# A change to a kernel

A Trainium2 kernel in Tile. Each change is traced through the code before it is run; then its result is given, and at the end why.

## The inputs

From the reference program:

~~~python
D_MODEL = 2048
BATCH = 1
SEQ = 256
DEPTH = 1
ATTN_HEADS = 8
HEAD_DIM = 128
ATTN_WIDTH = ATTN_HEADS * HEAD_DIM
CONV_WIDTH = D_MODEL // 2
CONV_K = 3
MOBA_BLOCK = 256
MOBA_TOP_K = 3
QUERY_CHUNK = 64
D_FF = 4 * D_MODEL
PLE_DIM = 256
RMS_EPS = 1e-6
IN_SIZES = (ATTN_WIDTH, ATTN_WIDTH, ATTN_WIDTH, CONV_WIDTH, CONV_WIDTH, CONV_WIDTH, D_MODEL, D_MODEL)
IN_COLS = sum(IN_SIZES)
kernel_name = 'hybrid_moba_shortconv_block'
_drawn_inputs = setup_inputs
def setup_inputs(seed: int = 0) -> dict:
    key = jax.random.key(seed)
    ks = jax.random.split(key, 16)
    f32 = jnp.float32
    def nrm(k, shape, scale):
        return jax.random.normal(k, shape, f32) * scale
    def gain(k, shape):
        return 1.0 + 0.05 * jax.random.normal(k, shape, f32)
    return {
        'x': nrm(ks[0], (BATCH, SEQ, D_MODEL), 1.0),
        'p': nrm(ks[1], (DEPTH, BATCH, SEQ, PLE_DIM), 1.0),
        'g_mix': gain(ks[2], (DEPTH, D_MODEL)),
        'w_in': nrm(ks[3], (DEPTH, D_MODEL, IN_COLS), D_MODEL ** -0.5),
        'g_q': gain(ks[4], (DEPTH, HEAD_DIM)),
        'g_k': gain(ks[5], (DEPTH, HEAD_DIM)),
        'w_conv': nrm(ks[6], (DEPTH, CONV_K, CONV_WIDTH), CONV_K ** -0.5),
        'w_attn_out': nrm(ks[7], (DEPTH, ATTN_WIDTH, D_MODEL), ATTN_WIDTH ** -0.5),
        'w_conv_out': nrm(ks[8], (DEPTH, CONV_WIDTH, D_MODEL), CONV_WIDTH ** -0.5),
        'w_o': nrm(ks[9], (DEPTH, D_MODEL, D_MODEL), D_MODEL ** -0.5),
        'g_mlp': gain(ks[10], (DEPTH, D_MODEL)),
        'w_up': nrm(ks[11], (DEPTH, D_MODEL, D_FF), D_MODEL ** -0.5),
        'w_down': nrm(ks[12], (DEPTH, D_FF, D_MODEL), D_FF ** -0.5),
        'g_ple': gain(ks[13], (DEPTH, D_MODEL)),
        'w_ple_gate': nrm(ks[14], (DEPTH, D_MODEL, D_MODEL), D_MODEL ** -0.5),
        'w_ple_proj': nrm(ks[15], (DEPTH, PLE_DIM, D_MODEL), PLE_DIM ** -0.5),
    }
def setup_inputs(seed=0):
    import zlib
    import numpy as np
    out = dict(_drawn_inputs(seed))
    spreads = {}
    factors = {'g_q': 8.0, 'g_k': 8.0, 'g_ple': 23.076}
    for name, (base, spread) in spreads.items():
        noise = np.random.default_rng([zlib.crc32(name.encode()), seed]).standard_normal(out[name].shape)
        drawn = base * np.exp(spread * noise) if base else spread * noise
        out[name] = __import__('jax').numpy.asarray(drawn.astype(out[name].dtype))
    for name, factor in factors.items():
        out[name] = (out[name] * factor).astype(out[name].dtype)
    return out
~~~

## The kernel

This version passes the check below. Parts that the changes do not touch are left out, as marked.

~~~python
from contextlib import ExitStack
import concourse.bass as bass
import concourse.tile as tile
from concourse import mybir
from concourse.masks import make_causal_mask, make_identity
from concourse._compat import with_exitstack
F32 = mybir.dt.float32
F32R = mybir.dt.float32r
BF16 = mybir.dt.bfloat16
AF = mybir.ActivationFunctionType
ALU = mybir.AluOpType
AX = mybir.AxisListType
PSUM = bass.MemoryType.PSUM
N_SLOT = 44
N_PART = 8
P = 128
S = 256
D = 2048
NT = S // P
HEADS = 8
HD = 128
CW = 512
KU = 4
UNIT = 2048
HALF = UNIT // 2
EPS = 1e-6
SCALE = HD ** -0.5
MASKED = -3.0e38
G_MIX, G_MLP, G_PLE, G_Q, G_K, W_CONV = 0, 16, 32, 48, 49, 50
N_VEC = W_CONV + 24
@with_exitstack
def hybrid_block_kernel(ctx: ExitStack, tc: tile.TileContext, ins: dict, out: bass.AP):
    nc = tc.nc
    const = ctx.enter_context(tc.tile_pool(name="const", bufs=1))
    wp = ctx.enter_context(tc.tile_pool(name="wp", bufs=N_PART))
    bp = ctx.enter_context(tc.tile_pool(name="bp", bufs=N_SLOT))
    sm = ctx.enter_context(tc.tile_pool(name="sm", bufs=2))
    pp = ctx.enter_context(tc.tile_pool(name="pp", bufs=1, space=PSUM))
    dram = ctx.enter_context(tc.tile_pool(name="dram", bufs=1, space=bass.MemoryType.DRAM))
    def slot(shape, dtype, name):
        return bp.tile(shape, dtype, tag="slot", name=name)
    banks = {"acc": [0, 1, 2, 3, 4, 5], "tr": [6, 7]}
    def psum(kind, shape, name):
        i = banks[kind].pop(0)
        banks[kind].append(i)
        return pp.tile(shape, F32, tag=f"b{i}", name=name)
    def bank(name):
        return psum("acc", [P, CW], name)
    ordered = [False]
    last_split = {}
    def behind(ins):
        prev = last_split[ins.ins.engine]
        order = mybir.DependencyInfo(mybir.DependencyClass.NoSync, mybir.DependencyReason.DATA)
        tc.add_manual_dep(ins.ins, prev, order, reason="behind")
    def inorder(ins):
        return tc.keep_in_program_order(ins) if ordered[0] else ins
    def act(*args, **kw):
        return inorder(nc.scalar.activation(*args, **kw))
    def mm(*args, **kw):
        return inorder(nc.tensor.matmul(*args, **kw))
    ordered_loads = [True]
    def load(*args):
        dma = nc.sync.dma_start(*args)
        return tc.keep_in_program_order(dma) if ordered[0] or ordered_loads[0] else dma
    class vec_ops:
        def __getattr__(self, name):
            return lambda *args, **kw: inorder(getattr(nc.vector, name)(*args, **kw))
    dve = vec_ops()
    vec = const.tile([P, N_VEC], F32, name="vec")
    nc.scalar.dma_start(vec, ins["vec"])
    zero = const.tile([P, CW], BF16, name="zero")
    dve.memset(zero, 0.0)
    idle = psum("tr", [P, CW], "idle")
    for _ in range(9):
        mm(idle, zero[:, :P], zero, start=True, stop=True)
    half = const.tile([P, 8], F32, name="half")
    dve.memset(half, -0.5)
    warm = const.tile([P, 8], F32, name="warm")
    act(warm, half, AF.Copy)
    ident = const.tile([P, P], F32, name="ident")
    make_identity(nc, ident)
    ones = const.tile([P, P], F32, name="ones")
# ... lines 83 to 87 left out
    def col(i):
        return vec[:, i:i + 1]
    def rsqrt_mean(dst, sumsq, n, k):
        dve.tensor_scalar(dst, sumsq, 1.0 / n, EPS, op0=ALU.mult, op1=ALU.add)
        nc.gpsimd.tensor_tensor(dst, dst, half[:, :k], op=ALU.pow)
    def high(hi, src):
        act(hi, src, AF.Copy)
    def low(lo, src, hi):
        dve.tensor_sub(lo, src, hi.bitcast(F32))
    def split(hi, lo, src, gain=None):
        if gain is None:
            pair = act(hi, src, AF.Copy), dve.tensor_sub(lo, src, hi.bitcast(F32))
            last_split.update((i.ins.engine, i.ins.name) for i in pair)
        else:
            act(hi, src, AF.Copy, scale=gain)
            dve.scalar_tensor_tensor(lo, src, gain, hi.bitcast(F32), op0=ALU.mult, op1=ALU.subtract)
    def xsplit(xs, k, src, gain=None, room=None):
        x = slot([P, 2, S], F32R, "x") if room is None else room
        split(x[:, 0, :], x[:, 1, :], src, gain)
        xs[k] = x
    pending = []
    def run_pending(n):
        for _ in range(min(n, len(pending))):
            pending.pop(0)()
    def split_half(raw, step=HALF, between=None):
        hi = wp.tile([P, HALF], F32R, tag="hi", name="w_hi")
        lo = wp.tile([P, HALF], F32R, tag="lo", name="w_lo")
        for i in range(0, HALF, step):
            if between:
                between(i // step)
            split(hi[:, i:i + step], lo[:, i:i + step], raw[:, i:i + step])
        return hi, lo
    def load_unit(w):
        raw = wp.tile([P, UNIT], F32, tag="raw", name="raw", bufs=4)
        load(raw, w)
        return [split_half(raw[:, h * HALF:(h + 1) * HALF]) for h in range(2)]
    def load_half(w):
        raw = wp.tile([P, HALF], F32, tag="raw", name="raw", bufs=4)
        load(raw, w)
        return split_half(raw)
    def load_rows(w):
        raw = wp.tile([P, UNIT], F32, tag="raw", name="raw", bufs=4)
        load(raw.rearrange("p (n f) -> p n f", n=4), w.rearrange("n p f -> p n f"))
        src = raw.rearrange("p (n k m) -> p k n m", n=4, k=KU)
        halves = []
        for h in range(2):
            hi = wp.tile([P, HALF], F32R, tag="hi", name="w_hi")
            lo = wp.tile([P, HALF], F32R, tag="lo", name="w_lo")
# ... lines 136 to 142 left out
        ps = [bank(f"ps_{name}_{t}") for t in range(NT)]
# ... lines 144 to 155 left out
    def qkv(c, loader=load_unit):
        return [lambda u=u: loader(ins["w_qkv"][c, u]) for u in range(4)]
    def tiles(wname, n, us=range(4)):
        w = ins[wname]
        return [lambda u=u: load_rows(w[n:n + 4, :, u * CW:(u + 1) * CW]) for u in us]
    def tile_of(wt, part, i):
        return wt[i // 8][part][:, (i % 8) * P:(i % 8 + 1) * P]
    def cols(wt, xs, name, at=0, nk=16, flush=None, ps=None):
        ps = bank(f"ps_{name}") if ps is None else ps
        def high(k):
            mm(ps, tile_of(wt, 0, at + k), xs[k].rearrange("p a s -> p (a s)"), start=k == 0, stop=k == nk - 1)
        for k in range(nk - 1):
            if k == flush:
                run_pending(len(pending))
            high(k)
        for k in range(nk):
            mm(ps[:, S:], tile_of(wt, 1, at + k), xs[k][:, 0, :], start=False, stop=False)
        high(nk - 1)
        return ps
    def summed(wt, xs, name, at=0, nk=16):
        ps = bank(f"ps_{name}")
        for k in range(nk):
            for part, i in ((0, 0), (0, 1), (1, 0)):
                mm(ps[:, :S], tile_of(wt, part, at + k), xs[k][:, i, :], start=(k, part, i) == (0, 0, 0), stop=k == nk - 1 and part == 1)
        return ps
    def total(dst, ps):
        act(dst, ps[:, S:], AF.Copy)
        dve.tensor_add(dst, ps[:, :S], dst)
    def temp(name):
        return sm.tile([P, S], F32, tag="temp", name=name, bufs=10)
    def square_sum(ss, i, src):
        if i == 0:
            act(ss, src, AF.Square)
        else:
            sq = slot([P, 2, S], F32, "sq")
            act(sq, src, AF.Square)
            dve.tensor_add(ss, ss, sq)
    def rstd_columns(ss, name, n=2):
        ps = psum("tr", [P, NT], f"ps_ss_{name}")
        for t in range(NT):
            for i in range(n):
                mm(ps[:, t:t + 1], ss[:, i, t * P:(t + 1) * P], ones[:, 0:1], start=i == 0, stop=i == n - 1)
        rstd = const.tile([P, NT], F32, name=f"rstd_{name}")
        rsqrt_mean(rstd, ps, D, NT)
        return rstd
    def one_part(ss):
        dve.tensor_add(ss[:, 0, :], ss[:, 0, :], ss[:, 1, :])
    def rstd_diag(rstd, name):
        diag = slot([P, NT, P], F32, f"diag_{name}")
        for t in range(NT):
            dve.tensor_scalar_mul(diag[:, t, :], ident, rstd[:, t:t + 1])
        return diag
    def rstd_rows(diag, name, tag="rstd_row"):
        ps = psum("tr", [P, S], f"ps_rstd_{name}")
        mm(ps, ones, diag.rearrange("p t s -> p (t s)"), start=True, stop=True)
        row = const.tile([P, S], F32, tag=tag, name=f"rstd_row_{name}")
        act(row, ps, AF.Copy)
        return row
    xT, st0, xraw = {}, {}, {}
    ss0 = slot([P, 2, S], F32, "ss0")
    def load_x(u, k=None):
        if u not in xraw:
            xraw[u] = slot([P, 2, S], F32, f"x_{u}")
        src = ins["xT"][u].rearrange("p (k s) -> p k s", s=S)
        if k is None:
            load(xraw[u], src)
        else:
            load(xraw[u][:, k, :], src[:, k, :])
    def first_chunks(chunks, names):
        ps = [[bank(f"ps_{name}_{t}") for t in range(NT)] for name in names]
        wt, raw = {}, {}
        ordered[0] = True
        def load_w(k, c):
            raw[k, c] = slot([P, CW], F32, "raw_first")
            load(raw[k, c], ins["w_qkv"][chunks[c], k // KU][:, k % KU * CW:(k % KU + 1) * CW])
        def product(c, k):
            hi, lo = (p[:, k % 2 * CW:(k % 2 + 1) * CW] for p in wt[c, k // 2])
            for i, w in ((0, hi), (0, lo), (1, hi)):
                for t in range(NT):
                    mm(ps[c][t], xT[k][:, i, t * P:(t + 1) * P], w, start=k == 0 and (i, w) == (0, hi), stop=k == 15 and i == 1)
        def parts(c, k):
            if k % 2 == 0:
                wt[c, k // 2] = tuple(wp.tile([P, HALF], F32R, tag=n, name=f"w_{n}") for n in ("hi", "lo"))
            return [p[:, k % 2 * CW:(k % 2 + 1) * CW] for p in wt[c, k // 2]]
        def load_k(k):
            if k == 0:
                load_w(0, 0)
                load_x(0, 0)
                load_w(0, 1)
                load_w(0, 2)
                load_x(0, 1)
            elif k < 16:
                for c in range(3):
                    load_w(k, c)
                if k % 2 == 1 and k < 15:
                    load_x(k // 2 + 1)
        for k in range(4):
            load_k(k)
        for k in range(16):
            load_k(k + 4)
            src, gain = xraw[k // 2][:, k % 2, :], col(G_MIX + k)
            x = xT[k] = slot([P, 2, S], F32R, "x")
            w = [parts(c, k) for c in range(3)]
            if k < 4:
                high(w[0][0], raw[k, 0])
# ... lines 261 to 284 left out
    def tokens(ps, name):
        parts = []
        for t in range(NT):
            raw = slot([P, CW], F32, f"{name}_{t}")
            act(raw, ps[t], AF.Copy, scale=st0["col"][:, t:t + 1])
            parts.append(raw)
        return parts
    def qk_evac(ps, name):
        parts = tokens(ps, name)
        ssq = sm.tile([P, NT, 4], F32, tag="ssqh", name=f"ssq_{name}")
        for t in range(NT):
            junk = sm.tile([P, HD], F32, tag="junk", name="junk", bufs=1)
            for h in range(4):
                act(junk, parts[t][:, h * HD:(h + 1) * HD], AF.Square, accum_out=ssq[:, t, h:h + 1])
        rinv = sm.tile([P, NT, 4, 1], F32, tag="rinvh", name=f"rinv_{name}")
        rsqrt_mean(rinv.rearrange("p t h o -> p (t h o)"), ssq.rearrange("p t h -> p (t h)"), HD, NT * 4)
        for t in range(NT):
            for h in range(4):
                x = parts[t][:, h * HD:(h + 1) * HD]
                dve.scalar_tensor_tensor(x, x, rinv[:, t, h, :], st0["gains"][:, name[0] == "k", :], op0=ALU.mult, op1=ALU.mult)
        rows_out = turned_room(f"turned_{name}")
        for t in range(NT):
            turn_out(rows_out[t * P:(t + 1) * P, :], parts[t])
        return rows_out
    def turn_out(dst, src, room=None):
        blocks = slot(src.shape, F32, "blocks") if room is None else room
        dve.transpose(blocks, src)
        nc.gpsimd.dma_start(dst, blocks if len(dst.shape) == 2 else blocks.rearrange("t (h c) -> t h c", c=S))
    def turn_in(dst, src):
        blocks = src.rearrange("(a i) (n b j) -> b i n a j", i=32, b=4, j=32)
        for b in range(4):
            nc.gpsimd.dma_start(dst[b * 32:(b + 1) * 32].rearrange("i n (a j) -> i n a j", j=32), blocks[b])
    def turned_room(name, tokens=S, columns=CW):
        return dram.tile([tokens, columns], F32, name=name)
    attnT, heads = {}, {}
    def head(h):
        c = h // 4
        o = (h % 4) * HD
        st = {}
        def fetch():
            st["qk"] = slot([P, 2, S], F32, f"qkT_{h}")
            for i, src in enumerate((qs[c], ks[c])):
                turn_in(st["qk"][:, i:i + 1, :], src[:, o:o + HD])
        def scores():
            if h % 4 < 3:
                heads[h + 1][0]()
            qk = st["qk"]
            ps = psum("tr", [P, 3, P], f"ps_s_{h}")
            mm(ps[:, 0, :], qk[:, 0, :P], qk[:, 1, :P], start=True, stop=True)
            mm(ps[:, 1:3, :], qk[:, 0, P:], qk[:, 1, :], start=True, stop=True)
            s = slot([P, 3, P], F32, f"s_{h}")
            dve.scalar_tensor_tensor(s, ps, SCALE, mask, op0=ALU.mult, op1=ALU.add)
            nmax = sm.tile([P, NT], F32, tag="nmax", name=f"nmax_{h}")
            den = sm.tile([P, NT], F32, tag="den", name=f"den_{h}")
            for t, part in enumerate((s[:, 0, :], s[:, 1:3, :].rearrange("p a b -> p (a b)"))):
                dve.tensor_reduce(nmax[:, t:t + 1], part, axis=AX.X, op=ALU.max, negate=True)
                act(part, part, AF.Exp, bias=nmax[:, t:t + 1], accum_out=den[:, t:t + 1])
            dve.reciprocal(den, den)
            dve.tensor_scalar_mul(s[:, 0, :], s[:, 0, :], den[:, 0:1])
            dve.tensor_scalar_mul(s[:, 1:3, :], s[:, 1:3, :], den[:, 1:2])
            out = turned_room(f"turned_p_{h}", P, 3 * P)
            turn_out(out, s.rearrange("p a b -> p (a b)"))
            st["pT"] = slot([P, 3, P], F32, f"pT_{h}")
            turn_in(st["pT"], out)
        def values():
            pT = st["pT"]
            ps = psum("tr", [P, S], f"ps_o_{h}")
            mm(ps, vs[c][0][:, o:o + HD], pT[:, 0:2, :], start=True, stop=False)
            mm(ps[:, P:], vs[c][1][:, o:o + HD], pT[:, 2, :], start=False, stop=True)
            xsplit(attnT, h, ps)
        heads[h] = fetch, scores, values
    for c in range(2):
# ... lines 357 to 368 left out
        heads[4 * c][0]()
        none = lambda: None
        if c == 0:
            pending.extend((none,) * 6 + (heads[0][1], none, none, none, heads[0][2], heads[1][1]))
            pending.extend((heads[2][1], none, none, heads[3][1], heads[1][2], none))
        else:
            for h in range(4, 8):
                pending.extend((heads[h][1], heads[h - 2][2], none))
            pending.extend((heads[6][2], lambda: conv(0), lambda: conv(1), heads[7][2], lambda: conv(2), lambda: conv(3)))
    convT, turned_c = {}, {}
    def conv(j):
        u, cb = (t[:, j % 2, :] for t in turned_c[j // 2])
        y = temp("y")
        behind(act(y, u, AF.Copy, scale=col(W_CONV + 16 + j)))
        for d, w in ((1, 8), (2, 0)):
            behind(dve.scalar_tensor_tensor(y[:, d:], u[:, :S - d], col(W_CONV + w + j), y[:, d:], op0=ALU.mult, op1=ALU.add))
        behind(dve.tensor_mul(y, y, cb))
        xsplit(convT, j, y)
    def turned_tiles(parts, name, room=None):
        out = dram.tile([2, S, S], F32, name=f"turned_{name}")
        for t in range(NT):
            turn_out(out[:, t * P:(t + 1) * P, :].rearrange("h t c -> t h c"), parts[t])
        halves = []
        for i in range(2):
            halves.append(slot([P, 2, S], F32, f"{name}_{i}") if room is None else room[:, 2 * i:2 * i + 2, :])
            turn_in(halves[i], out[i])
        return halves
    for q in range(2):
        u = tokens(rows(tiles("w_in", 8 + 4 * q), xT, f"cc_{q}"), f"u_{q}")
        ps = rows(tiles("w_in", 16 + 4 * q), xT, f"cx_{q}")
        for t in range(NT):
            dve.scalar_tensor_tensor(u[t], ps[t], st0["col"][:, t:t + 1], u[t], op0=ALU.mult, op1=ALU.mult)
        u = turned_tiles(u, f"uT_{q}", wp.tile([P, 4, S], F32, tag="t", name="uT", bufs=2))
        cb = tokens(rows(tiles("w_in", 4 * q), xT, f"cb_{q}"), f"cb_{q}")
        for i, pair in enumerate(zip(u, turned_tiles(cb, f"cbT_{q}"))):
            turned_c[2 * q + i] = pair
    pending.extend([none] * 10)
    for j in range(4, 8):
        pending.extend((lambda j=j: conv(j), none))
    def transposed(n, src, done):
        ps = psum("tr", [P, 2, S], f"tr_{n}")
        for i in range(2):
            o = (n + i) % 4 * P
            for t in range(NT):
                nc.tensor.transpose(ps[:, i, t * P:(t + 1) * P], src[t][:, o:o + P], ident)
        done(n, ps)
    mT, m_raw = {}, {}
    def split_m(n, src):
        room = wp.tile([P, 2, 2, S], F32R, tag="t", name="x_m", bufs=2) if n < 4 else None
        for i in range(2):
            xsplit(mT, n + i, src[i], room=None if room is None else room[:, i])
    def fetch_m(n, src):
        m_raw[n] = [temp(f"m_{n + i}") for i in range(2)]
        for i in range(2):
            o = (n + i) % 4 * P
            turn_in(m_raw[n][i].unsqueeze(1), src[:, o:o + P])
    for c in range(4):
        gates = []
        for i in range(2):
            ps = rows(tiles("w_in", 24 + 16 * i + 4 * c), xT, f"g{i}_{c}", pops=2)
            g = [slot([P, CW], F32, f"g{i}_{c}_{t}") for t in range(NT)]
            for t in range(NT):
                act(g[t], ps[t], AF.Sigmoid, scale=st0["col"][:, t:t + 1])
            gates.append(g)
        run_pending(len(pending))
        for i, xs in enumerate((attnT, convT)):
            ps = rows(tiles("w_branch", 4 * c, range(2 * i, 2 * i + 2)), xs, f"y{i}_{c}")
            for t in range(NT):
                dve.tensor_mul(gates[i][t], ps[t], gates[i][t])
        for t in range(NT):
            dve.tensor_add(gates[0][t], gates[0][t], gates[1][t])
        if c < 3:
            rows_out = turned_room(f"turned_m_{c}")
            for t in range(NT):
                turn_out(rows_out[t * P:(t + 1) * P, :], gates[0][t], gates[1][t])
            for n in (4 * c, 4 * c + 2):
                fetch_m(n, rows_out)
                pending.extend([lambda: None] * 3 + [lambda n=n: split_m(n, m_raw[n])])
        else:
            for n in (4 * c, 4 * c + 2):
                pending.append(lambda n=n, m=gates[0]: transposed(n, m, lambda n, ps: split_m(n, [ps[:, i, :] for i in range(2)])))
    r = {}
    def add_to_r(n, src):
        dst = r[n // 2][:, n % 2, :]
        for i in range(2):
            dve.tensor_add(dst, src[:, i * S:(i + 1) * S], dst)
    for u in range(8):
        r[u] = slot([P, 2, S], F32, f"r_{u}")
        load(r[u], ins["xT"][u].rearrange("p (k s) -> p k s", s=S))
    hT = {}
    ss1 = slot([P, 2, S], F32, "ss1")
    r_kept = [dram.tile([P, 2, S], F32, tag=f"r{u}", name=f"r_kept_{u}") for u in range(8)]
    for n in range(16):
        add_to_r(n, cols(load_unit(ins["w_o"][n]), mT, f"o_{n}", flush=12))
        xsplit(hT, n, r[n // 2][:, n % 2, :], col(G_MLP + n))
        if n % 2 == 1:
            square_sum(ss1, n // 2, r[n // 2])
            if n == 15:
                one_part(ss1)
            nc.gpsimd.dma_start(r_kept[n // 2], r[n // 2])
    LEAD = 6
    N_GROUP, GROUP = 6, 4
    N_BOTH = N_GROUP * GROUP
# ... lines 472 to 476 left out
    NU = len(units)
# ... lines 478 to 480 left out
    for i in range(N_GROUP):
        for side in ((0, 1), (1, 0))[i % 2]:
            items += [(side, j) for j in range(GROUP * i, GROUP * (i + 1))]
    items += [(0, j) for j in range(N_BOTH, 32)]
    first_of, last_of, seen, run = set(), set(), set(), []
    for a, b in zip([None] + items, items):
        if a is None or a[0] != b[0]:
            first_of.add(b)
            if a:
                last_of.add(a)
    FIRST = 5
    HALVED = {(0, 0), (0, 9)}
    staged = {g: [] for g in range(-2, NU + 4)}
    g = FIRST
    for a in items:
        assert g >= 2 * a[1] + 3
        for xs in ((0, 1), (2, 3)) if a in HALVED or a[1] >= N_BOTH else ((0, 1, 2, 3),):
            staged[g] = [(a, x) for x in xs]
            g += 1
    assert g == NU - 1
    def gate_part(n, wt, ks, first):
        ps = gates[n]
        def high_part(k):
            mm(ps, wt[0][:, k % 8 * P:(k % 8 + 1) * P], hP[k].rearrange("p a s -> p (a s)"), start=first and k == ks[0], stop=not first and k == ks[-1])
        last = 2 if first else 1
        for k in ks[:-last]:
            high_part(k)
        for k in ks:
            mm(ps[:, S:], wt[1][:, k % 8 * P:(k % 8 + 1) * P], hP[k][:, 0, :], start=False, stop=False)
        for k in ks[-last:]:
            high_part(k)
    def load_raw(g):
        if g < len(units) and g not in wU:
            kind, i = units[g]
            wU[g] = [wp.tile([P, UNIT], F32, tag="raw", name="raw", bufs=4)]
            if kind == "pg":
                for k, n in enumerate(i[:2]):
                    load(wU[g][0][:, k * HALF:(k + 1) * HALF], ins["w_ple_gate"][n][:, i[2] * HALF:(i[2] + 1) * HALF])
            else:
                load(wU[g][0], ins["w_up"][i] if kind == "up" else ins["w_down"][16 * i[0] + i[1]])
    def half_tiles(name):
        return tuple(wp.tile([P, HALF], F32R, tag=t, name=f"{name}_{t}") for t in ("hi", "lo"))
    def unit_half(g, h):
        if g >= len(units):
            return (lambda: None,) * 2
        raw = wU[g][0][:, h * HALF:(h + 1) * HALF]
        hi, lo = half_tiles("w")
        wU[g].append((hi, lo))
        return lambda: high(hi, raw), lambda: low(lo, raw, hi)
    LAST = len(items) - 8
    NATIVE = set(items[LAST:-4]) | {items[-1]}
    ADDED = {items[n] for n in range(GROUP, LAST) if (n - GROUP) % (2 * GROUP) in (0, 4, 6)} | set(items[LAST:])
    def pair_part(a, n, d):
        side, j = a
        n += 16 * (j // 8) + 8 * side
        k = 2 * (j % 8) + d
        return ins["w_down"][n:n + 4, :, k * P:(k + 1) * P].rearrange("n p m -> p n m")
    BLOCKS = ((0, 0), (4, 1), (4, 0), (0, 1))
    def load_pair(a):
        raw = wp.tile([P, 4, CW], F32, tag="raw", name="raw_s", bufs=4)
        wS[a]["raw"] = raw
        for i, block in enumerate(BLOCKS):
            if i != 2 or a not in ADDED:
                load(raw[:, i, :].rearrange("p (n m) -> p n m", n=4), pair_part(a, *block))
        if a in ADDED:
            nc.gpsimd.dma_start(wS[a]["t13"], raw[:, 0:2, :], accum_op=ALU.add)
    def load_added(a):
        wS[a] = {}
        if a in ADDED:
            t = wS[a]["t13"] = wp.tile([P, 2, CW], F32, tag="t", name="t13", bufs=2)
            for i in range(2):
                load(t[:, i, :].rearrange("p (n m) -> p n m", n=4), pair_part(a, *BLOCKS[2]))
    def sum_u(j):
        a11, a12, a21, a22 = (u_raw[2 * j + k][:, t * P:(t + 1) * P] for t in range(2) for k in range(2))
        s = slot([P, 4, P], F32, "s_raw")
        dve.tensor_sub(s[:, 0, :], a21, a22)
        dve.tensor_sub(s[:, 2, :], s[:, 0, :], a11)
        dve.tensor_sub(s[:, 1, :], a11, a21)
        dve.tensor_add(s[:, 3, :], a12, s[:, 2, :])
        return s
    def evacuated(ps, name, scale=None):
        st = slot([P, CW], F32, name)
        if scale is None:
            act(st, ps, AF.Copy)
        else:
            act(st, ps, AF.Copy, scale=scale)
        return st
    def keep(w, names, hi, lo):
        for i, name in enumerate(names):
            w[name] = hi[:, i * CW:(i + 1) * CW], lo[:, i * CW:(i + 1) * CW]
    def make(a, xs, evacuate, work):
        w, j = wS[a], a[1]
        raw = w["raw"]
        flat, halves = "p a f -> p (a f)", "p (a f) -> p a f"
        fresh = None
        if 0 in xs:
            if j not in sums:
                fresh = sum_u(j)
                sums[j] = tuple(slot([P, 4, P], F32R, f"s_{i}") for i in range(2))
            sh, sl = sums[j]
            for i, name in enumerate(("S1", "S3", "S2", "S4")):
                w[name] = sh[:, i, :], sl[:, i, :]
            if a in NATIVE:
                w["S1"], w["S3"] = fresh[:, 0, :], fresh[:, 1, :]
                fresh, sh, sl = (t[:, 2:, :] for t in (fresh, sh, sl))
            hi, lo = half_tiles("b")
            keep(w, ("B11", "B22"), hi, lo)
            src = raw[:, 0:2, :].rearrange(flat)
            high(hi, src)
            evacuate()
            if fresh is not None:
                high(sh, fresh)
            low(lo, src, hi)
            if a in ADDED:
                t13 = w["t13"]
            else:
                t13 = raw[:, 0:3:2, :]
                dve.tensor_add(t13, raw[:, 0:2, :], raw[:, 2:3, :].to_broadcast([P, 2, CW]))
            w["raw13"] = t13
        if 2 in xs:
            b21 = w["B21"] = tuple(slot([P, CW], F32R, f"b21_{n}") for n in range(2))
            high(b21[0], raw[:, 3, :])
            evacuate()
            out_turned()
            fill()
            dve.tensor_add(raw[:, 1, :], raw[:, 1, :], w["raw13"][:, 0, :])
            if 0 in xs:
                low(b21[1], raw[:, 3, :], b21[0])
                dve.tensor_add(raw[:, 3, :], raw[:, 1, :], raw[:, 3, :])
                raw24 = raw[:, 1:4:2, :]
            else:
                dve.tensor_add(raw[:, 2, :], raw[:, 1, :], raw[:, 3, :])
                low(b21[1], raw[:, 3, :], b21[0])
                raw24 = raw[:, 1:3, :]
                work()
        if 0 in xs:
            if fresh is not None:
                low(sl, fresh, sh)
            if 2 not in xs:
                work()
            out_turned()
            if a in NATIVE:
                w["T1"], w["T3"] = w["raw13"][:, 0, :], w["raw13"][:, 1, :]
                fill()
            else:
                t13 = half_tiles("t13")
                keep(w, ("T1", "T3"), *t13)
                view = [t.rearrange(halves, a=2) for t in t13]
                high(view[0], w["raw13"])
                fill()
                low(view[1], w["raw13"], view[0])
        if 2 in xs:
            t24 = half_tiles("t24")
            keep(w, ("T2", "T4"), *t24)
            view = [t.rearrange(halves, a=2) for t in t24]
            high(view[0], raw24)
            fill()
            low(view[1], raw24, view[0])
    PRODUCTS = ((("P1", "A11", "B11", 0, 3), ("P3", "S4", "B22", 0, 3)),
                (("P5", "S1", "T1", 0, 3), ("P7", "S3", "T3", 0, 2)),
                (("P7", "S3", "T3", 2, 3), ("P2", "A12", "B21", 0, 3)),
                (("P6", "S2", "T2", 0, 3), ("P4", "A22", "T4", 0, 3)))
    NAMES = ("P1", "P3", "P5", "P7", "P2", "P6", "P4")
    def products(a, x):
        j = a[1]
        for name, left, b, n0, n1 in PRODUCTS[x]:
            if a in first_of and n0 == 0:
                prod[name] = pp.tile([P, CW], F32, tag=f"b{int(name[1]) - 1}", name=name)
            if left[0] == "A":
                at = slice((int(left[1]) - 1) * P, int(left[1]) * P)
                k = 2 * j + int(left[2]) - 1
                xs = [uT[k][:, h, at] if k in uT else first_half(k)[:, h, :] for h in range(2)]
            else:
                xs = wS[a][left]
            if a in NATIVE and b in ("T1", "T3"):
                if n0 == 0:
                    mm(prod[name], xs, wS[a][b], start=a in first_of, stop=a in last_of or a == items[-1])
                continue
            for n in range(n0, n1):
                mm(prod[name], xs[n == 2], wS[a][b][n == 1], start=a in first_of and n == 0, stop=(a in last_of or a == items[-1]) and n == 2)
    parts = {(side, name): dram.tile([P, CW], F32, tag=f"part_{side}_{name}", name=f"part_{side}_{name}") for side in range(2) for name in NAMES}
    stored = set()
    def store(side, name):
        st = evacuated(prod[name], "part")
        how = {"accum_op": ALU.add} if (side, name) in stored else {}
        stored.add((side, name))
        nc.gpsimd.dma_start(parts[side, name], st, **how)
    def scaled(dst, src, by, other, how=ALU.add):
        dve.scalar_tensor_tensor(dst, src, by, other, op0=ALU.mult, op1=how)
    jobs, turns_due = [], []
    def fetch_part(side, h):
        tiles = {}
        for names in (("P2", "P4"), ("P3", "P5"), ("P1", "z"), ("P7", "P6")):
            t = slot([P, 2, S], F32, "part_in")
            for i, name in enumerate(names):
                tiles[name] = t[:, i, :]
                if name != "z":
                    load(tiles[name], parts[side, name][:, h * S:(h + 1) * S])
        p1, p2, p3, p4, p5, p6, p7, z = (tiles[n] for n in ("P1", "P2", "P3", "P4", "P5", "P6", "P7", "z"))
        def first():
            act(z, p1, AF.Copy, scale=up0)
            act(p1, p1, AF.Copy, scale=up1)
        jobs.extend((
            first,
            lambda: scaled(p7, p7, up1, p1),
            lambda: scaled(p2, p2, up0, z),
            lambda: scaled(p7, p6, up1, p7),
            lambda: scaled(z, p5, up0, z, ALU.subtract),
            lambda: scaled(p4, p4, up1, p7),
            lambda: (scaled(p3, p3, up0, z), turns_due.append((4 * side + h, (p2, p4)))),
            lambda: scaled(p5, p5, up1, p7, ALU.subtract),
            lambda: (scaled(p3, p6, down0, p3), turns_due.append((4 * side + 2 + h, (p3, p5)))),
        ))
    def turn_part(u, src):
        ps = bank("ps_part").rearrange("p (i s) -> p i s", i=2)
        for i in range(2):
            for t in range(NT):
                inorder(nc.tensor.transpose(ps[:, i, t * P:(t + 1) * P], src[t][:, i * P:(i + 1) * P], ident))
        def out():
            st = slot([P, 2, S], F32, "part_out")
            act(st, ps, AF.Copy)
            nc.gpsimd.dma_start(r_kept[u], st, accum_op=ALU.add)
        turned_out.append(out)
    filling, turned_out = [], []
    def out_turned():
        while turned_out:
            turned_out.pop(0)()
    def fill(n=1):
        for _ in range(min(n, len(filling))):
            filling.pop(0)()
    firsts = {}
    def first_half(k):
        return firsts[k // 4][:, k % 4 // 2]
    def up_sum(k, st):
        a = u_raw[k] = temp("a")
        dve.tensor_add(a, st[:, :S], st[:, S:])
    def up_parts(k):
        if k in uT:
            return uT[k], u_raw[k]
        return first_half(k), u_raw[k][:, :P]
    def up_high(k):
        act(u_raw[k], u_raw[k], AF.Relu)
        fill()
        act(u_raw[k], u_raw[k], AF.Square)
        fill()
        if k % 2 or k >= 2 * N_BOTH:
            uT[k] = slot([P, 2, S], F32R, "x")
        elif k % 4 == 0:
            firsts[k // 4] = slot([P, 2, 2, P], F32R, "x_first")
        x, src = up_parts(k)
        high(x[:, 0, :], src)
    def up_low(k):
        x, src = up_parts(k)
        low(x[:, 1, :], src, x[:, 0, :])
    def enter_high(n):
        hP[n] = slot([P, 2, S], F32R, "x")
        act(hP[n][:, 0, :], r[n // 2][:, n % 2, :], AF.Copy, scale=col(G_PLE + n))
    def enter_low(n):
        x = hP[n]
        dve.scalar_tensor_tensor(x[:, 1, :], r[n // 2][:, n % 2, :], col(G_PLE + n), x[:, 0, :].bitcast(F32), op0=ALU.mult, op1=ALU.subtract)
    squares = {}
    def square(u):
        squares[u] = slot([P, 2, S], F32, "sq") if squares else ss2
        act(squares[u], r[u], AF.Square)
    def add_square(u):
        if squares[u] is not ss2:
            dve.tensor_add(ss2, ss2, squares[u])
    def dn_done(q, n, st):
        y = temp("y_dn")
        dve.tensor_add(y, st[:, :S], st[:, S:])
        dve.tensor_mul(y, y, row1)
        to = r[n // 2][:, n % 2, :]
        if n < 12:
            nc.gpsimd.dma_start(to, y, accum_op=ALU.add)
        else:
            dve.tensor_add(to, to, y)
    def load_r(u):
        r[u] = slot([P, 2, S], F32, f"r_{u}")
        nc.gpsimd.dma_start(r[u], r_kept[u])
    fetching = {53: (1, 0), 56: (1, 1), 59: (0, 0), 62: (0, 1)}
    for g in range(2):
        load_raw(g)
        for h in range(2):
            for work in unit_half(g, h):
                work()
    load_raw(2)
    made = 4
    ended = None
    for g in range(NU):
        kind, i = units[g]
        ordered[0] = g > 1
        if g in (5, 7):
            banks["acc"] = [7, 5] if g == 5 else [7]
        reach = 1 if FIRST <= g < NU - 8 else 2
        for n in range(g + 2, g + reach + 2):
            load_raw(n)
        for a, x in staged[g + 1]:
            if x == 0:
                load_pair(a)
        for a, x in staged[g + 2]:
            if x == 0:
                load_added(a)
        if g in fetching:
            fetch_part(*fetching[g])
        for u in {NU - 8: (4, 5, 6, 7), NU - 4: (0, 1), NU - 3: (2, 3)}.get(g, ()):
            load_r(u)
        if g == NU - 3:
            ss2 = slot([P, 2, S], F32, "ss2")
        if g == NU - 2:
            praw = slot([P, 2, S], F32, "p")
            load(praw, ins["pT"].rearrange("p (k s) -> p k s", s=S))
        xs = hT if kind == "up" else {k: uT[16 * i[0] + k] for k in range(16)}
        ps = cols(wU[g][1:], xs, f"{kind}_{g}")
        ending = any(a in last_of for a, _ in staged[g - 1])
        carried = len(filling)
        if ending:
            assert not filling
            for a, x in staged[g - 1]:
                products(a, x)
        if g == 0:
            rstd1 = rstd_columns(ss1, "mlp", 1)
            scales = const.tile([P, 2 * NT], F32, name="scales")
            dve.tensor_mul(scales[:, :NT], rstd1, rstd1)
            dve.tensor_scalar_mul(scales[:, NT:], scales[:, :NT], -1.0)
            up0, up1, down0, down1 = (scales[:, t:t + 1] for t in range(2 * NT))
        if g == 1:
            row1 = rstd_rows(rstd_diag(scales, "mlp"), "mlp")
        done = [n for n in range(g) if n in evac] if g > 1 else []
        ups = [units[n][1] for n in done if units[n][0] == "up"]
        for k in ups:
            up_sum(k, evac.pop(done.pop(0)))
        halves = []
        while made < 2 * (g + reach) + 2 - (g == NU - 8):
            load_raw(made // 2)
            halves.append((made // 2, made % 2))
            made += 1
        for h in halves:
            on_act, on_dve = unit_half(*h)
            on_act()
            fill()
            on_dve()
        for k in ups:
            up_high(k)
        for k in ups:
            up_low(k)
        for n in done:
            dn_done(*units[n][1], evac.pop(n))
        taken = []
        queue = [] if ending else list(staged[g - 1])
        def take():
            if taken:
                return
            taken.append(evacuated(ps, kind))
            if ending:
                side = staged[g - 1][0][0][0]
                filling.extend(lambda name=name: store(side, name) for name in NAMES)
            if due and queue:
                products(*queue.pop(0))
                turn_part(*due.pop(0))
        due = [turns_due.pop(0)] if turns_due and queue else []
        def run_jobs():
            for _ in range(min(3, len(jobs))):
                jobs.pop(0)()
        fill(carried)
        if staged[g]:
            make(staged[g][0][0], [x for _, x in staged[g]], take, run_jobs)
        take()
        out_turned()
        if g == NU - 1:
            p1 = [evacuated(prod["P1"], "p1", by) for by in (up0, up1)]
            d, e = (slot([P, CW], F32, n) for n in "de")
            scaled(d, prod["P5"], up0, p1[0], ALU.subtract)
            scaled(e, prod["P3"], up0, d)
            f = slot([P, CW], F32, "f")
            scaled(f, prod["P7"], up1, p1[1])
        entering = {NU - 3: (8, 9), NU - 2: (10, 11, 12), NU - 1: (13, 14)}.get(g, ())
        for n in entering:
            enter_high(n)
            if n % 2 == 1:
                square(n // 2)
        for n in entering:
            enter_low(n)
        evac[g] = taken[0]
        if kind == "up" and i == 63:
            up_sum(i, evac.pop(g))
            up_high(i)
            up_low(i)
        for a, x in queue:
            products(a, x)
        assert not due
    assert not jobs and not turns_due
    half_of = {(n, h): (NU + n // 2 + (1 - h) * LEAD // 2, n % 2) for n in range(LEAD) for h in range(2)}
    def half_gate(n, h):
        g, i = half_of[n, h]
        if h == 1:
            gates[n] = bank(f"ps_pg_{n}")
        gate_part(n, wU[g][1 + i], range(8 * h, 8 * h + 8), h == 1)
    def prepare(n, h):
        g, i = half_of[n, h]
        if i == 0 and g not in wU:
            load_raw(g)
        return unit_half(g, i)
    def split_gate(n, h):
        for work in prepare(n, h):
            work()
    turned = {}
    def turn(n, m):
        transposed(n, m, lambda n, ps: turned.update({n // 2: ps}))
    def end_r(u):
        dve.tensor_add(r[u], turned[u], r[u])
        for n in (2 * u, 2 * u + 1):
            enter_high(n)
        square(u)
    def enter(u):
        for n in (2 * u, 2 * u + 1):
            enter_low(n)
    load_raw(NU + 3)
    banks["acc"], banks["tr"] = [7, 5, 1, 3, 4, 2], [0, 6]
    c11, u3, c12, c21, c22 = (slot([P, CW], F32, n) for n in ("c11", "u3", "c12", "c21", "c22"))
    scaled(c11, prod["P2"], up0, p1[0])
    scaled(u3, prod["P6"], up1, f)
    scaled(c21, prod["P4"], up1, u3)
    dn_done(3, 15, evac.pop(NU - 1))
    enter_high(15)
    square(7)
    enter_low(15)
    scaled(c12, prod["P6"], down0, e)
    scaled(c22, prod["P5"], up1, u3, ALU.subtract)
    half_gate(0, 1)
    low_part = {}
    def gate_high(n, h):
        do, low_part[n, h] = prepare(n, h)
        do()
# ... lines 914 to 916 left out
    for u in range(4):
        turn(*turns[u])
        end_r(u)
        gate_high(*weights[u + 1])
# ... lines 921 to 938 left out
    def finish(n, gate, proj):
# ... lines 940 to 943 left out
        else:
            dve.tensor_mul(y, gate[:, :S], row2)
        act(y, y, AF.Sigmoid)
        if n < 15:
            z = temp(f"proj_{n}")
# ... lines 949 to 955 left out
        dve.tensor_add(y, y, r[n // 2][:, n % 2, :])
        load(out[n * P:(n + 1) * P, :], y)
    ready, projs = [], {}
    for n in range(16):
        if n == 0:
            wproj = load_half(ins["w_ple_proj"][0])
            for m in range(4):
                projs[m] = evacuated(cols([wproj], pT, f"proj_{m}", at=2 * m, nk=2, ps=psum("tr", [P, CW], f"ps_proj_{m}")), "proj")
        elif n % 4 == 0:
            wproj = load_half(ins["w_ple_proj"][n // 4])
# ... lines 966 to 975 left out
        else:
            proj = (cols if n < 15 else summed)([wproj], pT, f"proj_{n}", at=2 * (n % 4), nk=2)
        ready.append((n, gate, proj))
        if n == 0:
            continue
# ... lines 981 to 985 left out
def _chunks(w):
    import numpy as _np
    k, n = w.shape
    w = w.reshape(k // (KU * P), KU, P, n // CW, CW).transpose(3, 0, 2, 1, 4)
    return _np.ascontiguousarray(w).reshape(n // CW, k // (KU * P), P, UNIT)
def _tiles(w):
    import numpy as _np
    k, n = w.shape
    w = w.reshape(k // D, 16, P, n // P, P).transpose(0, 3, 2, 1, 4)
    return _np.ascontiguousarray(w).reshape(-1, P, UNIT)
def kernel(**inputs):
# ... lines 997 to 999 left out
    a = {k: _np.asarray(v) for k, v in inputs.items()}
    def pairs(v):
        t = v.T.reshape(-1, 2, P, S).transpose(0, 2, 1, 3)
        return _np.ascontiguousarray(t).reshape(-1, P, 2 * S)
    lay = {"xT": pairs(a["x"][0]), "pT": pairs(a["p"][0, 0])[0]}
    rows = [a[k][0].reshape(-1, P) for k in ("g_mix", "g_mlp", "g_ple", "g_q", "g_k", "w_conv")]
    lay["vec"] = _np.ascontiguousarray(_np.concatenate(rows, axis=0).T)
# ... lines 1007 to 1015 left out
    ins = {
        k: nc.dram_tensor(f"in_{k}_dram", v.shape, mybir.dt.from_np(v.dtype), kind="ExternalInput").ap()
        for k, v in lay.items()
    }
    out = nc.dram_tensor("out_dram", (D, S), F32, kind="ExternalOutput").ap()
# ... lines 1021 to 1025 left out
~~~

## The check

Each version is built for the chip and then run in the instruction-level simulator with its race detector on. The run must end, and the outputs must be finite and agree with the reference within bounds. A version can fail by a data race, a semaphore race, a deadlock, NaN or inf, wrong values, a read of memory that it has not written, or a refusal by the build. The simulator fills memory that was never written with NaN and refuses most reads of bytes that still belong to an earlier tile. Tile gives a tile its slot at its first write; tiles of one tag take their slots in the order in which the code first writes them, while other ready work may be reordered; a deadlock over slots is found when the kernel is built.

## Change 1, to the kernel above

~~~diff
--- before.py
+++ after.py
@@ -601,7 +601,6 @@
             b21 = w["B21"] = tuple(slot([P, CW], F32R, f"b21_{n}") for n in range(2))
             high(b21[0], raw[:, 3, :])
             evacuate()
-            out_turned()
             fill()
             dve.tensor_add(raw[:, 1, :], raw[:, 1, :], w["raw13"][:, 0, :])
             if 0 in xs:
@@ -618,7 +617,6 @@
                 low(sl, fresh, sh)
             if 2 not in xs:
                 work()
-            out_turned()
             if a in NATIVE:
                 w["T1"], w["T3"] = w["raw13"][:, 0, :], w["raw13"][:, 1, :]
                 fill()
@@ -667,11 +665,11 @@
         nc.gpsimd.dma_start(parts[side, name], st, **how)
     def scaled(dst, src, by, other, how=ALU.add):
         dve.scalar_tensor_tensor(dst, src, by, other, op0=ALU.mult, op1=how)
-    jobs, turns_due = [], []
-    def fetch_part(side, h):
-        tiles = {}
-        for names in (("P2", "P4"), ("P3", "P5"), ("P1", "z"), ("P7", "P6")):
-            t = slot([P, 2, S], F32, "part_in")
+    jobs, later = [], {}
+    def add_parts(side, h):
+        tiles, pairs = {}, {}
+        for names in (("P1", "z"), ("P7", "P6"), ("P2", "P4"), ("P3", "P5")):
+            t = pairs[names[0]] = slot([P, 2, S], F32, "part_in")
             for i, name in enumerate(names):
                 tiles[name] = t[:, i, :]
                 if name != "z":
@@ -680,6 +678,19 @@
         def first():
             act(z, p1, AF.Copy, scale=up0)
             act(p1, p1, AF.Copy, scale=up1)
+        def turn(u, src, room):
+            flat = "p a s -> p (a s)"
+            dve.transpose(room.rearrange(flat), src.rearrange(flat))
+            rows_out = turned_room(f"turned_s_{u}", columns=S)
+            def out():
+                for t in range(NT):
+                    nc.gpsimd.dma_start(rows_out[t * P:(t + 1) * P, :], room[:, t, :])
+            def back():
+                st = slot([P, 2, S], F32, "part_out")
+                turn_in(st, rows_out)
+                later.setdefault(step[0] + 1, []).append(lambda: nc.gpsimd.dma_start(r_kept[u], st, accum_op=ALU.add))
+            later.setdefault(step[0] + 1, []).append(out)
+            later.setdefault(step[0] + 2, []).append(back)
         jobs.extend((
             first,
             lambda: scaled(p7, p7, up1, p1),
@@ -687,24 +698,13 @@
             lambda: scaled(p7, p6, up1, p7),
             lambda: scaled(z, p5, up0, z, ALU.subtract),
             lambda: scaled(p4, p4, up1, p7),
-            lambda: (scaled(p3, p3, up0, z), turns_due.append((4 * side + h, (p2, p4)))),
+            lambda: scaled(p3, p3, up0, z),
+            lambda: turn(4 * side + h, pairs["P2"], pairs["P1"]),
+            lambda: scaled(p3, p6, down0, p3),
             lambda: scaled(p5, p5, up1, p7, ALU.subtract),
-            lambda: (scaled(p3, p6, down0, p3), turns_due.append((4 * side + 2 + h, (p3, p5)))),
+            lambda: turn(4 * side + 2 + h, pairs["P3"], pairs["P7"]),
         ))
-    def turn_part(u, src):
-        ps = bank("ps_part").rearrange("p (i s) -> p i s", i=2)
-        for i in range(2):
-            for t in range(NT):
-                inorder(nc.tensor.transpose(ps[:, i, t * P:(t + 1) * P], src[t][:, i * P:(i + 1) * P], ident))
-        def out():
-            st = slot([P, 2, S], F32, "part_out")
-            act(st, ps, AF.Copy)
-            nc.gpsimd.dma_start(r_kept[u], st, accum_op=ALU.add)
-        turned_out.append(out)
-    filling, turned_out = [], []
-    def out_turned():
-        while turned_out:
-            turned_out.pop(0)()
+    filling, step = [], [0]
     def fill(n=1):
         for _ in range(min(n, len(filling))):
             filling.pop(0)()
@@ -757,7 +757,7 @@
     def load_r(u):
         r[u] = slot([P, 2, S], F32, f"r_{u}")
         nc.gpsimd.dma_start(r[u], r_kept[u])
-    fetching = {53: (1, 0), 56: (1, 1), 59: (0, 0), 62: (0, 1)}
+    adding = {53: (1, 0), 56: (1, 1), 59: (0, 0), 62: (0, 1)}
     for g in range(2):
         load_raw(g)
         for h in range(2):
@@ -780,8 +780,11 @@
         for a, x in staged[g + 2]:
             if x == 0:
                 load_added(a)
-        if g in fetching:
-            fetch_part(*fetching[g])
+        step[0] = g
+        for work in later.pop(g, ()):
+            work()
+        if g in adding:
+            add_parts(*adding[g])
         for u in {NU - 8: (4, 5, 6, 7), NU - 4: (0, 1), NU - 3: (2, 3)}.get(g, ()):
             load_r(u)
         if g == NU - 3:
@@ -826,7 +829,6 @@
         for n in done:
             dn_done(*units[n][1], evac.pop(n))
         taken = []
-        queue = [] if ending else list(staged[g - 1])
         def take():
             if taken:
                 return
@@ -834,18 +836,13 @@
             if ending:
                 side = staged[g - 1][0][0][0]
                 filling.extend(lambda name=name: store(side, name) for name in NAMES)
-            if due and queue:
-                products(*queue.pop(0))
-                turn_part(*due.pop(0))
-        due = [turns_due.pop(0)] if turns_due and queue else []
         def run_jobs():
-            for _ in range(min(3, len(jobs))):
+            for _ in range(min(4, len(jobs))):
                 jobs.pop(0)()
         fill(carried)
         if staged[g]:
             make(staged[g][0][0], [x for _, x in staged[g]], take, run_jobs)
         take()
-        out_turned()
         if g == NU - 1:
             p1 = [evacuated(prod["P1"], "p1", by) for by in (up0, up1)]
             d, e = (slot([P, CW], F32, n) for n in "de")
@@ -865,10 +862,10 @@
             up_sum(i, evac.pop(g))
             up_high(i)
             up_low(i)
-        for a, x in queue:
-            products(a, x)
-        assert not due
-    assert not jobs and not turns_due
+        if not ending:
+            for a, x in staged[g - 1]:
+                products(a, x)
+    assert not jobs and not later
     half_of = {(n, h): (NU + n // 2 + (1 - h) * LEAD // 2, n % 2) for n in range(LEAD) for h in range(2)}
     def half_gate(n, h):
         g, i = half_of[n, h]
~~~

### Trace

1. The hunks, in order.
- `make`: two `out_turned()` calls go.
- `fetch_part` becomes `add_parts`. The pair tiles (tag `slot`, 44 slots of 2 KiB) are created in a new order and kept in `pairs`. A local `turn` does a vector transpose into `room`, then DRAM `turned_s_{u}`, then a `part_out` slot, then an accumulate into `r_kept[u]`, spread over steps by `later`.
- `jobs`: 9 entries become 11, two of them turns.
- `turn_part` goes, and with it its PSUM bank and TensorE transposes. `turns_due` and `turned_out` go; `step` is new.
- The main loop sets `step[0] = g` and runs `later.pop(g, ())` before `add_parts` and `load_r`.
- `take` loses its early product. `run_jobs` takes 4. Products run at the end unless `ending`. The final assert changes.

2. Step numbers. `items` has 48 + 8 = 56 entries. `HALVED` adds 2 steps and the eight entries with j >= 24 add 8, so `staged` covers g = 5..70 and NU = 72. The steps for j = 24..31 are 55..70, two each. The `units` lines are left out, but the down units read `uT[48..63]` and `load_r(4..7)` comes at 64, so up units are 0..63 and down units 64..71.

3. When do jobs run? `work()` is reached only if exactly one half is staged: from the first `add_parts` (53) on, g = 55..70. There are 44 jobs, 4 a step, so 55..65. Turns sit at indices 7, 10, 18, 21, 29, 32, 40 and 43, which is steps 56, 57, 59, 60, 62, 63, 65, 65 for u = 4, 6, 5, 7, 0, 2, 1, 3. No index is reached before its `add_parts` (53, 56, 59, 62): index 11 is at 57, 22 at 60, 33 at 63.

4. Is each `r_kept[u]` complete before `load_r`? `out` is at s+1, `back` at s+2 and the accumulate at s+3. For u = 4, 6, 5, 7 that gives 59, 60, 62, 63, before 64. For u = 0 and 2 it gives 65 and 66. For u = 1 and 3 it gives 68: `later.pop` stands ahead of `load_r` in step 68, which loads 0 and 1, and u = 2, 3 load at 69. `back` adds to key g+1 while key g is already popped, so nothing is lost. The last key is 68, so `assert not jobs and not later` holds.

5. Arithmetic order. `first` makes z = up0·p1 and p1 = up1·p1. Then p7, p2, p7 with p6, z with p5, p4 and p3 follow as before. The p3-with-p6 job and the p5-with-p7 job swap; neither writes what the other reads. The values are the same.

6. Does a room overwrite live data? `turn(..., pairs["P2"], pairs["P1"])` overwrites p1 and z. Their last reads are job 2 (p1) and job 7 (`scaled(p3, p3, up0, z)`), both earlier. The second turn overwrites p7 and p6, last read by jobs 10 and 9. It comes eleventh, on the same ordered engine, and the semaphores are generated from the tile accesses. Both rooms are F32 and the transpose writes all 512 columns.

7. Layout. The old result was out[f, i, t·128+k] = src[t][k, i·128+f]. The vector transpose handles 32×32 blocks only, as the Trainium skill's VectorE page says, so the rest must move blocks. After it, row 32a+i, column 32c+j of `rows_out` holds orig[32a+j, 32c+i]. `turn_in` puts `src[32a+i, 128n+32b+j]` at `dst[32b+i, n, 32a+j]`, which is orig[32a+j, 128n+32b+i]. That is dst[f, n, token] = orig[token, 128n+f]. With P2/P4 and P3/P5 as token halves 0 and 1, this equals the old result. `out` writes both 128-row halves of the 256×256 room, so no DRAM byte is read unwritten.

8. DMA legality. The SBUF side takes partitions from dim 0 (`dst[b*32:(b+1)*32]`), later dims stay in the row, and the last dim is 32 contiguous elements. `turn_in` has the shape already used with 256×256 sources in `turned_tiles`. The accumulate is on gpsimd, where the Trainium skill's DMA page requires it, with F32 on both sides. That page also warns that an accumulate beside another access loses data; here the accesses are to `r_kept[u]`, a tracked tile: its first store, one accumulate, one load, in traced order.

9. PSUM. From g = 7 `banks["acc"] = [7]`, so dropping `bank("ps_part")` shifts no rotation, and both lists are reassigned after the loop. Nonending steps run every entry of `staged[g - 1]` at the end; ending steps run them early, as before. At g = 71, P1 and native P7 are complete before their evacuation.

10. Slots, the tight resource. Do rooms and `part_out` tiles held across steps exceed 44? Step 59: hT 16, uT 48..58 = 11, item 25 sums and b21 = 4, item 26 s_raw and sums = 3, `taken` 1, parts: st6, four of (1,1), four of (0,0) = 9. Total 44, which fits.

11. Step 62: hT 16, uT 48..61 = 14, item 27 s_raw 1 (native S1/S3 are read by products at the end of 62) and sums 2, `b21[0]` 1, `taken` 1, (0,0) 4, (0,1) 4, st7 1. That is 44 when `low(b21[1], ...)` first writes a 45th. The jobs that would free P2 of (0,0) come after it on the ordered vector queue. The old code also stood at 44 here, but freed its extra tile in the step.

12. Can st7 be released without passing `b21[1]`? Its last access is the accumulate traced at g = 63, `nc.gpsimd.dma_start(r_kept[u], st, accum_op=ALU.add)`. It is not passed through `inorder`, is no first write of a `slot` tile, and needs only `turn_in` (62), `out` (61), the transpose (60) and the earlier store of `r_kept[7]`. None needs `b21[1]`. Ready work may be reordered, so it can issue while the vector write waits. The count is then 43 + 1 = 44. This rests on that freedom; had the DMA been held in program order, it would be a slot cycle.

13. Other steps. 57: 33 + 6 = 39. 58: below 40. 60: 34 + 6 = 40. 61: 37 + 5 = 42, one more while P7 of (1,1) awaits `out`. At 63 the last up `cols` frees the 16 hT tiles. At 64..68 uT 16, r 4 to 6, an item or two at 5 to 7 and at most 6 part tiles stay well below 44. From 69 no part tile remains.

14. Names. `turn` inside `add_parts` is local and captured by its lambdas. `u`, `room`, `rows_out` and `st` are per call. The eight `turned_s_{u}` names are distinct. No printed use of a removed name remains.

15. Weighing. Values, order, layout and DRAM ordering all close. The riskiest new access is the `part_out` tile of u = 7, held over step 62 with all 44 slots taken. It closes by its unordered gpsimd accumulate, which waits on nothing blocked. The forecast is a pass, with a slot deadlock at the build as the remaining risk.

Verdict before the run: it passes the check (chance of passing: 77 in 100).

### Result

The version passed the check. It also gave the right result on a Trainium2 chip.

## Why change 1 passed

A near version deadlocked:

~~~text
DeadlockException: Deadlock detected!
Tile b21_1_11330 (needed by I-11336, InstTensorTensor from kernel.py::67) is waiting for a slot of tag 'slot' of pool 'bp' (bufs=44); all of that tag's slots are held by b21_0_11329, part_in_10811, part_in_10813, part_in_10815, part_in_10817, part_in_10819, part_in_10821, part_in_10823, part_in_11266, part_in_11268, part_in_11270, part_in_11272, part_in_11274, part_in_11276, part_in_11278, s_0_11238, s_1_11239, up_11332, x_10419, x_10524, x_10651, x_10747, x_10869, x_10966, x_11061, x_11155, x_11230, x_11326, x_4789, x_4837, x_4887, x_4935, x_4987, x_5035, x_5087, x_5135, x_5187, x_5235, x_528 [cut]
[cut]
~~~

From that version to this one (the hunks that bear on the fault; one other is left out):

~~~diff
--- before.py
+++ after.py
@@ -667,31 +667,27 @@
         dve.scalar_tensor_tensor(dst, src, by, other, op0=ALU.mult, op1=how)
     jobs, later = [], {}
-    def add_parts(side):
-        tiles = {}
-        for name in ("P1", "P7", "P2", "P6", "P5", "P4", "P3"):
-            tiles[name] = slot([P, CW], F32, "part_in")
-            load(tiles[name], parts[side, name])
-        p1, p2, p3, p4, p5, p6, p7 = (tiles[f"P{i}"] for i in range(1, 8))
-        z = slot([P, CW], F32, "part_in")
+    def add_parts(side, h):
+        tiles, pairs = {}, {}
+        for names in (("P1", "z"), ("P7", "P6"), ("P2", "P4"), ("P3", "P5")):
+            t = pairs[names[0]] = slot([P, 2, S], F32, "part_in")
+            for i, name in enumerate(names):
+                tiles[name] = t[:, i, :]
+                if name != "z":
+                    load(tiles[name], parts[side, name][:, h * S:(h + 1) * S])
+        p1, p2, p3, p4, p5, p6, p7, z = (tiles[n] for n in ("P1", "P2", "P3", "P4", "P5", "P6", "P7", "z"))
         def first():
             act(z, p1, AF.Copy, scale=up0)
             act(p1, p1, AF.Copy, scale=up1)
-        def turn(i, pair):
-            room = turned_room(f"turned_s_{side}_{i}")
-            blocks = [slot([P, CW], F32, "blocks") for _ in range(NT)]
-            for t in range(NT):
-                dve.transpose(blocks[t], pair[t])
+        def turn(u, src, room):
+            flat = "p a s -> p (a s)"
+            dve.transpose(room.rearrange(flat), src.rearrange(flat))
+            rows_out = turned_room(f"turned_s_{u}", columns=S)
             def out():
                 for t in range(NT):
-                    nc.gpsimd.dma_start(room[t * P:(t + 1) * P, :], blocks[t])
+                    nc.gpsimd.dma_start(rows_out[t * P:(t + 1) * P, :], room[:, t, :])
             def back():
-                st = []
-                for k in range(2):
-                    st.append(slot([P, 2, S], F32, "part_out"))
-                    turn_in(st[k], room[:, k * S:(k + 1) * S])
-                def add():
-                    for k in range(2):
-                        nc.gpsimd.dma_start(r_kept[4 * side + 2 * i + k], st[k], accum_op=ALU.add)
-                later.setdefault(step[0] + 1, []).append(add)
+                st = slot([P, 2, S], F32, "part_out")
+                turn_in(st, rows_out)
+                later.setdefault(step[0] + 1, []).append(lambda: nc.gpsimd.dma_start(r_kept[u], st, accum_op=ALU.add))
             later.setdefault(step[0] + 1, []).append(out)
             later.setdefault(step[0] + 2, []).append(back)
@@ -703,9 +699,9 @@
             lambda: scaled(z, p5, up0, z, ALU.subtract),
             lambda: scaled(p4, p4, up1, p7),
-            lambda: turn(0, (p2, p4)),
             lambda: scaled(p3, p3, up0, z),
+            lambda: turn(4 * side + h, pairs["P2"], pairs["P1"]),
+            lambda: scaled(p3, p6, down0, p3),
             lambda: scaled(p5, p5, up1, p7, ALU.subtract),
-            lambda: scaled(p3, p6, down0, p3),
-            lambda: turn(1, (p3, p5)),
+            lambda: turn(4 * side + 2 + h, pairs["P3"], pairs["P7"]),
         ))
     filling, step = [], [0]
@@ -762,5 +758,5 @@
         r[u] = slot([P, 2, S], F32, f"r_{u}")
         nc.gpsimd.dma_start(r[u], r_kept[u])
-    adding = {53: 1, 58: 0}
+    adding = {53: (1, 0), 56: (1, 1), 59: (0, 0), 62: (0, 1)}
     for g in range(2):
         load_raw(g)
@@ -842,5 +838,5 @@
                 filling.extend(lambda name=name: store(side, name) for name in NAMES)
         def run_jobs():
-            for _ in range(min(2, len(jobs))):
+            for _ in range(min(4, len(jobs))):
                 jobs.pop(0)()
         fill(carried)
~~~

The tightest place is step g = 62, where `low(b21[1], raw[:, 3, :], b21[0])` first writes its slot before `work()`. Counted: 16 hT tiles, 14 uT tiles (48 to 61), 2 sums, `b21[0]`, the `up` evacuation, 4 part tiles of (0, 0) and 4 of (0, 1) make 42. The `part_out` tile of u = 7 makes 43. The native item's `s_raw` can leave while the vector engine waits, because its last readers are TensorE products already made ready at 61. So `b21[1]` has a slot.

What keeps this right is `adding = {53: (1, 0), 56: (1, 1), 59: (0, 0), 62: (0, 1)}` with four pair tiles a fetch and `min(4, len(jobs))`.

The near version loads whole parts at 53 and 58 and runs two jobs a step. At 58 only six side 1 jobs are done, so 7 `part_in` of side 1 and 7 of side 0 stand: the 14 in the message. With 16 hT, 10 uT, 2 sums, `b21_0` and `up` that is 44. The jobs that would free side 1 follow `b21_1` on the ordered vector queue. The deciding rule, slots given at first write and a cycle found at build, comes from the task's statement and the message.

The trace in hindsight. The forecast was right. Steps 10 to 13, the slot counts, decided it.

Step 11, "That is 44 when `low(b21[1], ...)` first writes a 45th": false. It holds `s_raw`, which the ready TensorE products at the end of 62 release; 43 stay. The message agrees: its printed holders go from `s_1_11239` to `up_11332` with no `s_raw`, though item 25 is native too.

Step 12, "The count is then 43 + 1 = 44": 42 + 1 = 43 once st7 has gone. "it would be a slot cycle": false; with st7 held the count is 43 + 1 = 44, which fits (not run).

The result settles the slot doubt and, for these inputs, the layout. Step 2 inferred the `units` order, because the lines that build it are left out.

To carry over. When a change holds tiles of a shared tag across steps, count the holders at each first write that precedes, on the same ordered engine, the work that frees them. Leave out tiles whose last readers sit on another engine and are ready: neither they nor the work ahead of them there depends on that first write.
